# Prompt mixing phase: PSUM row placement of the odd heads in the chunked scan, with the evacuations that read it

A Trainium2 kernel in raw Bass, reviewed for correctness before it was run.

## The reference

~~~python
import math
import jax
import jax.numpy as jnp
from jax import lax
import numpy as np
D_MODEL = 1024
BATCH = 1
SEQ = 1024
DEPTH = 1
DEC_BATCH = 8
DEC_SEQ = 16
PAST_LEN = 256
CHUNK = 64
N_META = 16
Q_BLOCK = 128
RWKV_HEAD_DIM = 64
RWKV_WIDTH = D_MODEL // 2
RWKV_HEADS = RWKV_WIDTH // RWKV_HEAD_DIM
DECAY_LORA = 64
AAA_LORA = 64
GATE_LORA = 128
DECAY_SCALE = 0.6065306597126334
V_HEAD = 64
MLA_WIDTH = D_MODEL - RWKV_WIDTH
MLA_HEADS = MLA_WIDTH // V_HEAD
Q_LORA = 384
KV_LORA = 256
QK_NOPE = 64
QK_ROPE = 32
ATTN_SCALE = (QK_NOPE + QK_ROPE) ** -0.5
ROPE_THETA = 10000.0
MIX_WIDTH = RWKV_WIDTH + MLA_WIDTH
C_RWKV = 3 * RWKV_WIDTH + DECAY_LORA + AAA_LORA + GATE_LORA
C_MLA = Q_LORA + KV_LORA + QK_ROPE
C_IN = C_RWKV + C_MLA
D_FF = 4 * D_MODEL
LN_EPS = 1e-5
RMS_EPS = 1e-6
GN_EPS = 64e-5
DEEPNORM_ALPHA = (2.0 * DEPTH) ** 0.25
DEEPNORM_BETA = (8.0 * DEPTH) ** -0.25
NEG_INF = -1e30
kernel_name = 'hymba_rwkv7_mla_streaming_encoder_step'
def _layernorm(x, g, b):
    xf = x.astype(jnp.float32)
    mu = jnp.mean(xf, -1, keepdims=True)
    var = jnp.mean(jnp.square(xf - mu), -1, keepdims=True)
    return ((xf - mu) * lax.rsqrt(var + LN_EPS) * g + b).astype(x.dtype)
def _rmsnorm(x, g):
    xf = x.astype(jnp.float32)
    return (xf * lax.rsqrt(jnp.mean(xf * xf, -1, keepdims=True) + RMS_EPS) * g).astype(x.dtype)
def _rope_tables(pos):
    inv = ROPE_THETA ** (-jnp.arange(0, QK_ROPE, 2, dtype=jnp.float32) / QK_ROPE)
    ang = pos.astype(jnp.float32)[:, None] * inv[None, :]
    return jnp.cos(ang), jnp.sin(ang)
def _rope(x, cos, sin):
    half = QK_ROPE // 2
    x1, x2 = x[..., :half], x[..., half:]
    return jnp.concatenate([x1 * cos - x2 * sin, x1 * sin + x2 * cos], axis=-1).astype(x.dtype)
def _project(xn, shift_prev, w_in, mu_shift):
    p = jnp.einsum('bld,dc->blc', xn, w_in)
    pr, pm = p[..., :C_RWKV], p[..., C_RWKV:]
    prev = jnp.concatenate([shift_prev.astype(pr.dtype), pr[:, :-1]], axis=1)
    return pr + mu_shift * (prev - pr), pm, pr[:, -1:]
def _rwkv7(pr_s, s0, w_decay_up, decay_base, w_aaa_up, aaa_base, w_gate_up, k_k, k_a, r_k, gn_g, gn_b):
    f32 = jnp.float32
    p = pr_s.astype(f32)
    b, l, _ = p.shape
    W = RWKV_WIDTH
    o_ad = 3 * W + DECAY_LORA
    o_gd = o_ad + AAA_LORA
    r, k, v = p[..., :W], p[..., W:2 * W], p[..., 2 * W:3 * W]
    wd, ad, gd = p[..., 3 * W:o_ad], p[..., o_ad:o_gd], p[..., o_gd:]
    w = jnp.exp(-DECAY_SCALE * jax.nn.sigmoid(decay_base + jnp.tanh(wd) @ w_decay_up))
    a = jax.nn.sigmoid(aaa_base + ad @ w_aaa_up)
    g = jax.nn.sigmoid(gd) @ w_gate_up
    heads = lambda t: t.reshape(b, l, RWKV_HEADS, RWKV_HEAD_DIM)
    kk = heads(k * k_k)
    kk = kk / jnp.maximum(jnp.sqrt(jnp.sum(kk * kk, -1, keepdims=True)), 1e-12)
    kt = k * (1.0 + (a - 1.0) * k_a)
    tm = lambda t: jnp.moveaxis(t, 1, 0)
    xs = (tm(heads(r)), tm(heads(w)), tm(heads(kt)), tm(heads(v)), tm(kk), tm(heads(a)))
    def step(S, inp):
        r_t, w_t, k_t, v_t, kk_t, a_t = inp
        sa = jnp.einsum('bhij,bhj->bhi', S, -kk_t)
        S = S * w_t[..., None, :] + sa[..., :, None] * (kk_t * a_t)[..., None, :] + v_t[..., :, None] * k_t[..., None, :]
        return S, jnp.einsum('bhij,bhj->bhi', S, r_t)
    S, ys = lax.scan(step, s0.astype(f32), xs)
    y = jnp.moveaxis(ys, 0, 1)
    mu = jnp.mean(y, -1, keepdims=True)
    var = jnp.mean(jnp.square(y - mu), -1, keepdims=True)
    yn = ((y - mu) * lax.rsqrt(var + GN_EPS)).reshape(b, l, W) * gn_g + gn_b
    bonus = (jnp.sum(heads(r * kt * r_k), -1, keepdims=True) * heads(v)).reshape(b, l, W)
    return ((yn + bonus) * g).astype(pr_s.dtype), S
def _mla_q(pm, q_norm_g, w_qb, cos, sin):
    b, l, _ = pm.shape
    q = jnp.einsum('blr,rc->blc', _rmsnorm(pm[..., :Q_LORA], q_norm_g), w_qb)
    q = q.reshape(b, l, MLA_HEADS, QK_NOPE + QK_ROPE)
    return q[..., :QK_NOPE], _rope(q[..., QK_NOPE:], cos[None, :, None], sin[None, :, None])
def _mla_latent(pm, kv_norm_g, cos, sin):
    c = _rmsnorm(pm[..., Q_LORA:Q_LORA + KV_LORA], kv_norm_g)
    kr = _rope(pm[..., Q_LORA + KV_LORA:], cos[None], sin[None])
    return c, kr
def _mla_expand(c, w_kvb):
    b, l, _ = c.shape
    kv = jnp.einsum('blr,rc->blc', c, w_kvb).reshape(b, l, MLA_HEADS, QK_NOPE + V_HEAD)
    return kv[..., :QK_NOPE], kv[..., QK_NOPE:]
def _mla_attend(q_nope, q_rope, k_nope, k_rope, v, mask):
    s = jnp.einsum('bqhd,bkhd->bhqk', q_nope, k_nope) + jnp.einsum('bqhr,bkr->bhqk', q_rope, k_rope)
    s = s.astype(jnp.float32) * ATTN_SCALE
    if mask is not None:
        s = jnp.where(mask, s, NEG_INF)
    p = jax.nn.softmax(s, axis=-1).astype(v.dtype)
    return jnp.einsum('bhqk,bkhd->bqhd', p, v)
def _mla_prompt_attention(qn, qr, kn, kr, v, cid):
    b, l = qn.shape[0], qn.shape[1]
    seq = l - N_META
    meta_o = _mla_attend(qn[:, :N_META], qr[:, :N_META], kn[:, :N_META], kr[:, :N_META], v[:, :N_META], None)
    n_blk = seq // Q_BLOCK
    blocks = lambda t: jnp.moveaxis(t[:, N_META:].reshape((b, n_blk, Q_BLOCK) + t.shape[2:]), 1, 0)
    cq = cid[N_META:].reshape(n_blk, Q_BLOCK)
    def one_block(args):
        qn_i, qr_i, cq_i = args
        mask = cid[None, :] <= cq_i[:, None]
        return _mla_attend(qn_i, qr_i, kn, kr, v, mask)
    o = lax.map(one_block, (blocks(qn), blocks(qr), cq))
    o = jnp.moveaxis(o, 0, 1).reshape(b, seq, MLA_HEADS, V_HEAD)
    return jnp.concatenate([meta_o, o], axis=1)
def _merge(o_rw, o_at, mla_out_g, w_out):
    b, l = o_rw.shape[0], o_rw.shape[1]
    o_at = _rmsnorm(o_at.reshape(b, l, MLA_WIDTH), mla_out_g).astype(o_rw.dtype)
    return jnp.einsum('blc,cd->bld', jnp.concatenate([o_rw, o_at], axis=-1), w_out)
def _post(x, mix, ln1_g, ln1_b, w_up, w_down, ln2_g, ln2_b):
    h = _layernorm(DEEPNORM_ALPHA * x + mix, ln1_g, ln1_b)
    f = jnp.einsum('blf,fd->bld', jnp.square(jax.nn.relu(jnp.einsum('bld,df->blf', h, w_up))), w_down)
    return _layernorm(DEEPNORM_ALPHA * h + f, ln2_g, ln2_b)
def setup_inputs(seed: int = 0) -> dict:
    key = jax.random.key(seed)
    keys = jax.random.split(key, 40)
    def nrm(i, shape, scale=1.0):
        return scale * jax.random.normal(keys[i], shape, jnp.float32)
    Dp = DEPTH
    return {
        'x_prompt': nrm(0, (BATCH, SEQ, D_MODEL)),
        'x_sample': nrm(1, (DEC_BATCH, DEC_SEQ, D_MODEL)),
        'cache_mla_latent': nrm(2, (Dp, DEC_BATCH, PAST_LEN, KV_LORA)),
        'cache_mla_rope': nrm(3, (Dp, DEC_BATCH, PAST_LEN, QK_ROPE)),
        'state_rwkv': nrm(4, (Dp, DEC_BATCH, RWKV_HEADS, RWKV_HEAD_DIM, RWKV_HEAD_DIM), 0.1),
        'state_shift': nrm(5, (Dp, DEC_BATCH, 1, C_RWKV)),
        'meta_tokens': nrm(6, (N_META, D_MODEL)),
        'ln_in_g': 1.0 + nrm(7, (D_MODEL,), 0.05),
        'ln_in_b': nrm(8, (D_MODEL,), 0.02),
        'w_in': nrm(9, (Dp, D_MODEL, C_IN), D_MODEL ** -0.5),
        'mu_shift': jax.random.uniform(keys[10], (Dp, C_RWKV), jnp.float32),
        'w_decay_up': nrm(11, (Dp, DECAY_LORA, RWKV_WIDTH), DECAY_LORA ** -0.5),
        'decay_base': nrm(12, (Dp, RWKV_WIDTH), 0.5),
        'w_aaa_up': nrm(13, (Dp, AAA_LORA, RWKV_WIDTH), AAA_LORA ** -0.5),
        'aaa_base': nrm(14, (Dp, RWKV_WIDTH), 0.5),
        'w_gate_up': nrm(15, (Dp, GATE_LORA, RWKV_WIDTH), GATE_LORA ** -0.5),
        'k_k': 0.85 + nrm(16, (Dp, RWKV_WIDTH), 0.1),
        'k_a': 1.0 + nrm(17, (Dp, RWKV_WIDTH), 0.1),
        'r_k': nrm(18, (Dp, RWKV_WIDTH), 0.1),
        'gn_g': 1.0 + nrm(19, (Dp, RWKV_WIDTH), 0.05),
        'gn_b': nrm(20, (Dp, RWKV_WIDTH), 0.02),
        'q_norm_g': 1.0 + nrm(21, (Dp, Q_LORA), 0.05),
        'w_qb': nrm(22, (Dp, Q_LORA, MLA_HEADS * (QK_NOPE + QK_ROPE)), Q_LORA ** -0.5),
        'kv_norm_g': 1.0 + nrm(23, (Dp, KV_LORA), 0.05),
        'w_kvb': nrm(24, (Dp, KV_LORA, MLA_HEADS * (QK_NOPE + V_HEAD)), KV_LORA ** -0.5),
        'mla_out_g': 1.0 + nrm(25, (Dp, MLA_WIDTH), 0.05),
        'w_out': nrm(26, (Dp, MIX_WIDTH, D_MODEL), DEEPNORM_BETA * MIX_WIDTH ** -0.5),
        'ln1_g': 1.0 + nrm(27, (Dp, D_MODEL), 0.05),
        'ln1_b': nrm(28, (Dp, D_MODEL), 0.02),
        'w_up': nrm(29, (Dp, D_MODEL, D_FF), D_MODEL ** -0.5),
        'w_down': nrm(30, (Dp, D_FF, D_MODEL), DEEPNORM_BETA * D_FF ** -0.5),
        'ln2_g': 1.0 + nrm(31, (Dp, D_MODEL), 0.05),
        'ln2_b': nrm(32, (Dp, D_MODEL), 0.02),
    }
def reference(x_prompt, x_sample, cache_mla_latent, cache_mla_rope, state_rwkv, state_shift,
              meta_tokens, ln_in_g, ln_in_b, w_in, mu_shift, w_decay_up, decay_base, w_aaa_up,
              aaa_base, w_gate_up, k_k, k_a, r_k, gn_g, gn_b, q_norm_g, w_qb, kv_norm_g, w_kvb,
              mla_out_g, w_out, ln1_g, ln1_b, w_up, w_down, ln2_g, ln2_b):
    b_p, seq = x_prompt.shape[0], x_prompt.shape[1]
    b_s, dec_seq = x_sample.shape[0], x_sample.shape[1]
    meta = jnp.broadcast_to(meta_tokens.astype(x_prompt.dtype)[None], (b_p, N_META, D_MODEL))
    hp = _layernorm(jnp.concatenate([meta, x_prompt], axis=1), ln_in_g, ln_in_b)
    hs = _layernorm(x_sample, ln_in_g, ln_in_b)
    cos_p, sin_p = _rope_tables(jnp.arange(N_META + seq))
    cos_s, sin_s = _rope_tables(PAST_LEN + jnp.arange(dec_seq))
    cid_p = jnp.concatenate([jnp.full((N_META,), -1, jnp.int32), jnp.arange(seq, dtype=jnp.int32) // CHUNK])
    lat_p, rope_p, wkv_p, shift_p = [], [], [], []
    lat_s, rope_s, wkv_s, shift_s = [], [], [], []
    for l in range(DEPTH):
        rw = (w_decay_up[l], decay_base[l], w_aaa_up[l], aaa_base[l], w_gate_up[l],
              k_k[l], k_a[l], r_k[l], gn_g[l], gn_b[l])
        post = (ln1_g[l], ln1_b[l], w_up[l], w_down[l], ln2_g[l], ln2_b[l])
        pr, pm, last = _project(hp, jnp.zeros((b_p, 1, C_RWKV), hp.dtype), w_in[l], mu_shift[l])
        o_rw, s_fin = _rwkv7(pr, jnp.zeros((b_p, RWKV_HEADS, RWKV_HEAD_DIM, RWKV_HEAD_DIM), jnp.float32), *rw)
        qn, qr = _mla_q(pm, q_norm_g[l], w_qb[l], cos_p, sin_p)
        c_p, kr_p = _mla_latent(pm, kv_norm_g[l], cos_p, sin_p)
        kn, vv = _mla_expand(c_p, w_kvb[l])
        o_at = _mla_prompt_attention(qn, qr, kn, kr_p, vv, cid_p)
        hp = _post(hp, _merge(o_rw, o_at, mla_out_g[l], w_out[l]), *post)
        lat_p.append(c_p)
        rope_p.append(kr_p)
        wkv_p.append(s_fin.astype(x_prompt.dtype))
        shift_p.append(last)
        pr, pm, last = _project(hs, state_shift[l], w_in[l], mu_shift[l])
        o_rw, s_fin = _rwkv7(pr, state_rwkv[l], *rw)
        qn, qr = _mla_q(pm, q_norm_g[l], w_qb[l], cos_s, sin_s)
        c_s, kr_s = _mla_latent(pm, kv_norm_g[l], cos_s, sin_s)
        c_all = jnp.concatenate([cache_mla_latent[l].astype(c_s.dtype), c_s], axis=1)
        kr_all = jnp.concatenate([cache_mla_rope[l].astype(kr_s.dtype), kr_s], axis=1)
        kn, vv = _mla_expand(c_all, w_kvb[l])
        o_at = _mla_attend(qn, qr, kn, kr_all, vv, None)
        hs = _post(hs, _merge(o_rw, o_at, mla_out_g[l], w_out[l]), *post)
        lat_s.append(c_s)
        rope_s.append(kr_s)
        wkv_s.append(s_fin.astype(state_rwkv.dtype))
        shift_s.append(last)
    y_prompt = hp[:, N_META:]
    y_sample = hs
    return (y_prompt, y_sample,
            jnp.stack(lat_p), jnp.stack(rope_p), jnp.stack(wkv_p), jnp.stack(shift_p),
            jnp.stack(lat_s), jnp.stack(rope_s), jnp.stack(wkv_s), jnp.stack(shift_s))
_drawn_inputs = setup_inputs
def setup_inputs(seed=0):
    import zlib
    import numpy as np
    out = dict(_drawn_inputs(seed))
    spreads = {}
    factors = {'gn_g': 6.479, 'gn_b': 28.356, 'q_norm_g': 3.456, 'mla_out_g': 3.258, 'ln2_b': 2.747}
    for name, (base, spread) in spreads.items():
        noise = np.random.default_rng([zlib.crc32(name.encode()), seed]).standard_normal(out[name].shape)
        drawn = base * np.exp(spread * noise) if base else spread * noise
        out[name] = jnp.asarray(drawn.astype(out[name].dtype))
    for name, factor in factors.items():
        out[name] = (out[name] * factor).astype(out[name].dtype)
    return out
~~~

## The kernel before

This version passed the check below.

Parts that the change does not touch are left out, as marked.

~~~python
from contextlib import ExitStack
import numpy as np
import concourse.bass as bass
from concourse import mybir
F32 = mybir.dt.float32
F32R = mybir.dt.float32r
I32 = mybir.dt.int32
ALU = mybir.AluOpType
ACT = mybir.ActivationFunctionType
X = mybir.AxisListType.X
P = 128
D = 1024
KD = D // P
META = 16
SEQ = 1024
DEC_B, DEC_T = 8, 16
PAST = 256
SAMPLE = DEC_B * DEC_T
PROMPT = META + SEQ
TOKENS = PROMPT + SAMPLE
HEADS, HD = 8, 64
W = HEADS * HD
PAIRS = HEADS // 2
LORA = 64
C_RWKV = 3 * W + 2 * LORA + P
Q_LORA, KV_LORA, ROPE, NOPE = 384, 256, 32, 64
C_IN = C_RWKV + Q_LORA + KV_LORA + ROPE
QH = NOPE + ROPE
D_FF = 4 * D
ALPHA = 2.0 ** 0.25
LN_EPS, RMS_EPS, GN_EPS = 1e-5, 1e-6, 64e-5
DECAY = 0.6065306597126334
SCALE = QH ** -0.5
RSQRT_SEED = 0x5F3759DF
TILES = [(0, META)] + [(META + P * i, P) for i in range(SEQ // P + 1)]
LAST = len(TILES) - 1
class Semaphores:
    def __init__(self, nc, all_, prefix):
        self.nc, self.all, self.prefix, self.known = nc, all_, prefix, {}
    def __call__(self, name):
        if name not in self.known:
            self.known[name] = self.nc.alloc_semaphore(name=self.prefix + name)
# ... lines 43 to 69 left out
CH = C_IN // 8
N_CH = C_IN // CH
STRIP = 32
N_STRIP = P // STRIP
CS = CH // N_STRIP
EARLY = 2
META_W = 2
ORDER = list(range(1, META_W + 1)) + [0] + list(range(META_W + 1, LAST + 1))
NW = len(ORDER)
COLS = [P * (w - (w > META_W)) for w in range(NW)]
BATCHES = [(0, 1), (1, 2)] + [(w, w + 2) for w in range(2, NW, 2)]
RING = 4
# ... lines 82 to 89 left out
FIRST = first_pair()
def turned_after(c, w):
    return (c, w) == (1, 0) if w == 0 else c == 0 and w + 1 < NW
def phase_project(nc, io, M):
    with ExitStack() as ctx:
        def sb(name, shape, dt=F32):
            return ctx.enter_context(nc.sbuf_tensor(name, shape, dt))
        S = Semaphores(nc, io["semaphores"], "a_")
# ... lines 98 to 110 left out
        pT = [ctx.enter_context(nc.psum_tensor(f"a_pT{i}", [P, 4, P], F32)) for i in range(4)]
        pO = [ctx.enter_context(nc.psum_tensor(f"a_pO{i}", [P, 512], F32)) for i in range(4)]
# ... lines 113 to 389 left out
BLK = 3
N_BLK = (SEQ + SAMPLE) // (BLK * P)
N_TILE = BLK * N_BLK
NT = BLK * P
NF = D_FF // P
N_UNIT = NF * N_BLK
RAW = 4
def phase_mlp(nc, io):
    with ExitStack() as ctx:
        def sb(name, shape, dt=F32):
            return ctx.enter_context(nc.sbuf_tensor(name, shape, dt))
        S = Semaphores(nc, io["semaphores"], "c_")
# ... lines 402 to 415 left out
        pY = [ctx.enter_context(nc.psum_tensor(f"c_pY{i}", [P, 512], F32)) for i in range(2 * BLK)]
        pU = [ctx.enter_context(nc.psum_tensor(f"c_pU{i}", [P, 512], F32)) for i in range(2)]
# ... lines 418 to 423 left out
        LAST_WO_SHARED = 3
        LATE = 4
# ... lines 426 to 446 left out
        def _(sp):
# ... lines 448 to 507 left out
            for t in range(BLK):
                T = N_TILE - BLK + t
# ... lines 510 to 513 left out
        def _(pool):
            scaled = [0]
            def scale(T, kind):
                if T == 0:
                    pool.wait_ge(S("ln1_g_landed" if kind == "h1" else "ln2_g_landed"), 16)
# ... lines 519 to 540 left out
            for b in range(N_BLK):
                first, kind = (N_TILE - BLK, "h1") if b == 0 else (BLK * (b - 1), "y")
                for f in range(NF):
                    square(NF * b + f)
                    if 5 <= f < 5 + 2 * BLK:
                        T = first + (f - 5) // 2
# ... lines 547 to 622 left out
        def _(dve):
# ... lines 624 to 732 left out
            T = N_TILE - BLK
# ... lines 734 to 746 left out
        def _(pe):
            def turn(T, h1=False, units=(0, 1)):
                for i in units:
# ... lines 750 to 762 left out
                    last.then_inc(S("turned"), 1)
            def add_rows(t, lhs, hi, lo, first=False, final=False, banks_free=None):
                for half in range(2):
                    if banks_free:
# ... lines 767 to 770 left out
                return last
            def out_rows(T, k, banks_free=None):
                z, t = T // BLK % 2, T % BLK
                lhs = (zT_hi[z][:, k, P * t:P * (t + 1)], zT_lo[z][:, k, P * t:P * (t + 1)])
# ... lines 775 to 831 left out
            for b in range(N_BLK):
# ... lines 833 to 849 left out
                T = BLK * (b + 1)
# ... lines 851 to 884 left out
CHUNK = 64
HALF = -0.5 * DECAY
LEVELS = {META: 3, P: 5}
N_CONST = 6
C_LOWER, C_UPPER, C_UPPER_EQ, C_IDENT, C_UPPER_16, C_EQ_TWICE = range(N_CONST)
C_PAIR = C_LOWER
# ... lines 891 to 915 left out
ROWS_EARLY = (("k_k", W), ("k_a", W), ("r_k", W), ("gn_g", W), ("gn_b", W), ("kv_norm_g", KV_LORA), ("mla_out_g", W))
def mix_weights(sb):
    M = {
# ... lines 919 to 933 left out
def mix_weights_late(sb):
    M = {n: sb(f"m_{n}", [P, W]) for n in ("a", "kt", "gate", "bonus", "gate0", "bonus0", "zr", "SA")}
# ... lines 936 to 952 left out
SAMPLE_AHEAD = ("shift", "norm", "lora", "turn_lora", "key_squares", "key_norm", "lora_up", "decay", "keys", "products")
LATE = {True: ("mean", "keys", "latent_keys"),
# ... lines 955 to 1003 left out
def phase_mix_prompt(nc, io, M):
    with ExitStack() as ctx:
        def sb(name, shape, dt=F32):
            return ctx.enter_context(nc.sbuf_tensor(name, shape, dt))
        def psum(name, shape):
            return ctx.enter_context(nc.psum_tensor(name, shape, F32))
        S = Semaphores(nc, io["semaphores"], "b_")
# ... lines 1011 to 1020 left out
        KT, RT = sb("b_KT", [P, PAIRS, P]), sb("b_RT", [P, PAIRS, P])
# ... lines 1022 to 1026 left out
        IA, XA, F = (sb(f"b_{n}", [P, HEADS, CHUNK]) for n in ("IA", "XA", "F"))
        XC, QP = (sb(f"b_{n}", [P, 2, HEADS, CHUNK]) for n in ("XC", "QP"))
        X0, CM, QM, PM = XC[:, 0], XC[:, 1], QP[:, 0], QP[:, 1]
        zr, SA = M["zr"], M["SA"]
        state = sb("b_state", [P, PAIRS, HD])
        mixed = M["mixed"]
        ssq = sb("b_ssq", [P, 4])
# ... lines 1034 to 1040 left out
        OT = sb("b_OT", [P, PAIRS, P])
# ... lines 1042 to 1044 left out
        SC = psum("b_SC", [P, SEQ])
        O = psum("b_O", [P, PAIRS, P])
        ZY = psum("b_ZY", [P, 1024]).rearrange("p (g x k d) -> p g x k d", g=2, x=2, k=PAIRS)
        Z, Y = ZY[:, :, 0], ZY[:, :, 1]
        J = Jobs(S, [psum(f"b_R{i}", [P, 512]) for i in range(3)], "b")
        ident = M["const"][:, C_IDENT, :]
        upper, upper_eq = (M["const"][:, m, :] for m in (C_UPPER, C_UPPER_EQ))
        low_c, up_c = (M["const"][:, C_PAIR, CHUNK * m:CHUNK * m + CHUNK] for m in range(2))
        eq_c, twice_c = (M["const"][:, C_EQ_TWICE, CHUNK * m:CHUNK * m + CHUNK] for m in range(2))
        NP = len(TILES) - 1
        stat = sb("b_stat", [P, 80])
        n2, rk, t8, bs, mu8, v8, rs8, mm, rs, rsm = (stat[:, 8 * m:8 * m + 8] for m in range(10))
        mxc, nb = sb("b_mx", [P, 8]), sb("b_nb", [P, 8])
        ms, rs2, t2 = sb("b_ms", [P, 4]), sb("b_rs2", [P, 4]), sb("b_t2", [P, 4])
        den = sb("b_den", [P, 8])
        block = ctx.enter_context(nc.Block())
        def bc(ap8, n):
            return ap8[0:n, :].unsqueeze(2).to_broadcast([n, HEADS, HD])
        def rows_of(n, c):
            return slice(CHUNK * c, CHUNK * c + min(n, CHUNK))
        def by_pair(row):
            return row.rearrange("p (k g d) -> p g k d", k=PAIRS, g=2)
        def four(bank, n, rows=None):
            return bank[0:(n if rows is None else rows), 0:4 * n].rearrange("p (k n) -> p k n", k=4)
        def chunk_no(i, c_):
            return 0 if i == 0 else 2 * i - 1 + c_
        def wait_shifted(eng, i):
            if i >= EARLY:
                eng.wait_ge(S("shifted"), i + 1 - EARLY)
        def wait_rows(eng, i):
            if i >= EARLY:
                eng.wait_ge(S(f"pr_landed{i % 2}"), 16 * (i // 2))
        def key_jobs(i):
            return [list(range(j, min(j + 4, i + 1))) for j in range(1, i + 1, 4)]
        @block.tensor
        def _(pe):
            def times_state(out, lhs, R):
                for k in range(PAIRS):
                    for g in range(2):
                        r = slice(HD * g, HD * g + HD)
                        last = pe.matmul(out[R, g, k, :], lhs[r, k, R], state[r, k, :],
                                         start=False, stop=True, skip_group_check=True)
                return last
            def gram(i, jobs, n):
                m = min(n, CHUNK)
                banks = [J.fill(pe, (i, jobs, 0)), spare if jobs == "A" else J.fill(pe, (i, jobs, 1))]
                for x, (lhs, rhs) in enumerate(grams[jobs]):
                    for k in range(PAIRS):
                        for ck in range(1 if n < P else 2):
                            C = rows_of(n, ck)
                            for g in range(2):
                                r, at = slice(HD * g, HD * g + HD), CHUNK * (PAIRS * x + k)
                                ends[g] = pe.matmul(banks[g][C, at:at + m], lhs[r, k, C], rhs[r, k, C],
                                                    start=True, stop=True)
                J.filled(ends[0])
# ... lines 1100 to 1103 left out
            spare = O[:, :, :].rearrange("p k n -> p (k n)")
            grams = {"A": [(KT, BT)], "XC": [(BTn, KT), (khT, KT)], "QP": [(khT, RT), (BT, RT)]}
            ends = [None, None]
            def both_chunks(i, name, v, n, lhs, rhs):
                m = min(n, CHUNK)
                bank = J.fill(pe, (i, name, v))
                for h in range(HEADS):
                    for ck in range(1 if n < P else 2):
                        C = rows_of(n, ck)
                        last = pe.matmul(bank[C, CHUNK * h:CHUNK * h + m], lhs[C, h, 0:m], rhs[C, h, 0:m],
                                         start=True, stop=True)
                J.filled(last)
            for step, i, v in schedule():
# ... lines 1117 to 1141 left out
                if step == "lora_up":
                    pe.wait_ge(S("laT_out"), i + 1)
                    J.wait_taken(pe, (i, "loraT"))
                    if i == 0:
                        pe.wait_ge(S("ones_set"), 1)
                    for name, lhs, rhs in (("dec", laT[:, 0, 0:n], M["wdec"]), ("aaa", laT[:, 1, 0:n], M["waaa"]),
                                           ("gate", lgT[:, 0:n], M["wgate"])):
                        bank = J.fill(pe, (i, name))
                        J.filled(pe.matmul(bank[0:n, :], lhs, rhs[:, :], start=True, stop=True))
                if step == "decay":
                    J.wait_taken(pe, (i, "dec"))
# ... lines 1153 to 1189 left out
                if step in ("turn_sides", "turn"):
                    if step == "turn" and i:
                        pe.wait_ge(S("q_ready"), i)
                        for g in range(2):
                            turns(("qT", g), lambda b: [(b[0:QH, k * n:k * n + n], q[0:n, 4 * g + k, :])
                                                        for k in range(4)])
                    for name, src in ((("KT", w_ex), ("RT", w_inc)) if step == "turn_sides" else (("khT", kt), ("BT", a))):
                        if name == "RT" and not i:
                            continue
                        pe.wait_ge(S(f"{name}_src"), i if name == "RT" else i + 1)
                        turns(name, lambda b: [(b[:, k * n:k * n + n], src[0:n, P * k:P * k + P]) for k in range(4)])
                chunks = range(1 if n < P else 2)
                if step == "grams":
                    pe.wait_ge(S("BTp_out"), i + 1)
                    for name in ("KT", "khT", "BT"):
                        J.wait_taken(pe, (i, name))
                    gram(i, "XC", n)
                    gram(i, "A", n)
                if step == "grams_q":
                    J.wait_taken(pe, (i, "RT"))
                    gram(i, "QP", n)
                if step == "through":
                    for g in range(2):
                        J.wait_taken(pe, (i, "XC", g))
                        if i:
                            J.wait_taken(pe, (i, "QP", g))
                    if i:
                        pe.wait_ge(S("zr_ready"), chunk_no(i, 0))
                    if i >= 2:
                        pe.wait_ge(S("y_out"), i - 1)
                    for out, lhs in ((Z, CM), (Y, QM)) if i else ((Z, CM),):
                        for h in range(HEADS):
                            for ck in chunks:
                                C = rows_of(n, ck)
                                pe.matmul(out[C, h % 2, h // 2, :], lhs[C, h, 0:min(n, CHUNK)], V[C, HD * h:HD * h + HD],
                                          start=lhs is CM and h < 2, stop=False, skip_group_check=True)
                if step == "newton_t":
                    if v:
                        J.wait_taken(pe, (i, "X", v - 1))
                    else:
                        J.wait_taken(pe, (i, "A", 0))
                        pe.wait_ge(S("A1_taken"), i + 1)
                        for g in range(2):
                            J.wait_taken(pe, (i, "XC", g))
                    both_chunks(i, "T", v, n, XA if v else X0, IA)
                if step == "newton_x":
                    J.wait_taken(pe, (i, "T", v))
                    both_chunks(i, "X", v, n, F, XA if v else X0)
                if step in ("scan_z", "scan_sa", "scan_s"):
                    m = chunk_no(i, v)
                    R = rows_of(n, v)
                if step == "scan_z":
                    if v == 0:
                        J.wait_taken(pe, (i, "X", LEVELS[n] - 1))
                    pe.wait_ge(S("state_ready"), m + 1)
                    if v == 1:
                        pe.wait_ge(S("y_part"), 2 * i - 1)
                    times_state(Z, KT, R).then_inc(S("z_ready"), 1)
                if step == "scan_sa":
                    bank_sa, bank = J.fill(pe, (i, "SA", v)), J.fill(pe, (i, "S", v))
                    for h in range(HEADS):
                        cols = slice(HD * h, HD * h + HD)
                        out = bank[HD * (h % 2):HD * (h % 2) + HD, HD * (h // 2):HD * (h // 2) + HD]
                        pe.matmul(out, kt[R, cols], p_[R, 2 * W + HD * h:2 * W + HD * h + HD],
                                  start=h < 2, stop=False, skip_group_check=True)
                    pe.wait_ge(S("zr_ready"), m + 1)
                    for h in range(HEADS):
                        last = pe.matmul(bank_sa[R, HD * h:HD * h + HD], XA[R, h, 0:min(n, CHUNK)],
                                         zr[R, HD * h:HD * h + HD], start=True, stop=True)
                    J.filled(last)
                    if i:
                        times_state(Y, RT, R).then_inc(S("y_state"), 1)
                if step == "scan_s":
                    J.wait_taken(pe, (i, "SA", v))
                    bank = J.banks[J.number[(i, "S", v)] % len(J.banks)]
                    for h in range(HEADS):
                        cols = slice(HD * h, HD * h + HD)
                        out = bank[HD * (h % 2):HD * (h % 2) + HD, HD * (h // 2):HD * (h // 2) + HD]
                        last = pe.matmul(out, a[R, cols], SA[R, cols], start=False, stop=True, skip_group_check=True)
                    J.filled(last)
                    if i:
                        pe.wait_ge(S("y_state"), m)
                        for h in range(HEADS):
                            last = pe.matmul(Y[R, h % 2, h // 2, :], PM[R, h, 0:CHUNK], SA[R, HD * h:HD * h + HD],
                                             start=False, stop=True, skip_group_check=True)
                        last.then_inc(S("y_part"), 1)
                if step == "score":
                    if v == 0:
                        for g in range(2):
                            J.wait_taken(pe, (i, ("qT", g)))
                        J.wait_taken(pe, (i, "kn"))
                        J.wait_taken(pe, (i, "cT"))
                        bank = J.fill(pe, (i, "sm"))
                        for h in range(HEADS):
                            last = pe.matmul(bank[0:n, META * h:META * h + META], qT[0:QH, h, 0:n], kTall[0:QH, h, 0:META],
                                             start=True, stop=True)
# ... lines 1286 to 1295 left out
                    for k0 in range(0, P * i, 512):
                        k1 = min(k0 + 512, P * i)
                        last = pe.matmul(SC[:, k0:k1], qT[:, v, :], kTall[:, v, META + k0:META + k1],
                                         start=True, stop=True)
# ... lines 1300 to 1334 left out
        def _(sp):
            def load(i):
                t0, n = TILES[i]
                if i >= EARLY:
                    sp.wait_ge(S("state_ready"), chunk_no(i - 1, 0) + 1)
                    sp.wait_ge(S("bonus_ready"), i - 1)
                    sp.dma_start(pr[i % 2][0:n, :], io["p"][1 + t0:1 + t0 + n, :]).then_inc(S(f"pr_landed{i % 2}"), 16)
                    for name in ("KT", "RT", "khT", "BT"):
                        if (i - 1, name) in J.number:
                            J.wait_filled(sp, (i - 1, name))
# ... lines 1345 to 1386 left out
            sp.wait_ge(S("state_ready"), chunk_no(NP - 1, 1) + 2)
            sp.dma_start(io["o_state_p"].rearrange("(g p) v -> p g v", p=P), state[:, :, :]).then_inc(S("state_stored"), 16)
            sp.wait_ge(S("state_stored"), 16)
            sp.wait_ge(S("c_stored"), 16 * NP)
# ... lines 1391 to 1395 left out
        def _(pool):
            step = Steps(pool, S("pool_step"))
            for s, i, v in schedule():
# ... lines 1399 to 1405 left out
                if s == "turn" and i:
                    pool.wait_ge(S("q_ready"), i)
                    if i >= 2:
# ... lines 1409 to 1411 left out
                        pool.wait_ge(S("past_set"), i - 1)
                    pool.memset(kTall[QH:QH + 1, :, t0 + CHUNK:t0 + P], 1.0).then_inc(S("later_set"), 1)
                    pool.wait_ge(S("later_set"), i)
                if s == "squares":
# ... lines 1416 to 1462 left out
                if s == "variance":
                    pool.wait_ge(S("yn_ready"), i)
                    pool.tensor_tensor(zr[:, :], zr[:, :], M["gn_g"][:, :], ALU.mult).then_inc(S("yg_ready"), 1)
        @block.scalar
        def _(act):
            for s, i, v in schedule(scalar=True):
# ... lines 1469 to 1491 left out
                if s == "lora":
                    wait_shifted(act, i)
                    act.activation(la[0:n, :], p_[0:n, 3 * W:3 * W + LORA], ACT.Tanh).then_inc(S("la_ready"), 1)
                    act.activation(lg[0:n, :], p_[0:n, 3 * W + 2 * LORA:C_RWKV], ACT.Tanh, scale=0.5)\
                       .then_inc(S("lg_tanh"), 1)
                    act.wait_ge(S("lg_tanh"), i + 1)
                    act.activation(lg[0:n, :], lg[0:n, :], ACT.Copy, scale=0.5, bias=0.5).then_inc(S("la_ready"), 1)
                if s == "turn_lora":
                    bank = J.take(act, (i, "loraT"))
# ... lines 1501 to 1503 left out
                if s == "lora_up":
# ... lines 1505 to 1510 left out
                    for name, dst in (("dec", td), ("aaa", a)):
                        bank = J.take(act, (i, name))
                        J.taken(act.activation(dst[0:n, :], bank[0:n, :], ACT.Tanh, scale=0.5), (i, name))
                    bank = J.take(act, (i, "gate"))
                    J.taken(act.activation(gate[0:n, :], bank[0:n, :], ACT.Copy), (i, "gate"))
                if s == "decay":
                    if i == 1:
                        J.wait_filled(act, (0, "KT"))
                        act.wait_ge(S("BT_src"), 1)
                    bank = J.take(act, (i, "inc"))
                    inc, inv, ex, col = (0, 1, 2, 4 if i == 0 else 3) if i < NP else (5, 6, 7, 4)
                    act.activation(w_inc[0:n, :], bank[0:n, :], ACT.Exp, scale=HALF, bias=M["cvec"][0:n, inc:inc + 1])\
                       .then_inc(S("winc_ready"), 1)
                    J.taken(act.activation(w_inv[0:n, :], bank[0:n, :], ACT.Exp, scale=-HALF,
                                           bias=M["cvec"][0:n, inv:inv + 1]), (i, "inc"))
                    bank = J.take(act, (i, "ex"))
                    J.taken(act.activation(w_ex[0:n, :], bank[0:n, :], ACT.Exp, scale=HALF,
                                           bias=M["cvec"][0:n, ex:ex + 1]), (i, "ex"))
                    bank = J.take(act, (i, "total"))
                    to, m = (wl, 2) if i < NP else (M["wl"], DEC_B)
                    J.taken(act.activation(to[:, :, :], bank[:, 0:PAIRS * m].rearrange("p (g c) -> p g c", g=PAIRS), ACT.Exp,
                                           scale=HALF, bias=M["cvec"][:, col:col + 1]), (i, "total"))
                if s == "key_squares":
                    act.wait_ge(S("kk0_ready"), i + 1)
# ... lines 1535 to 1545 left out
                if s == "turn_sides":
                    bank = J.take(act, (i, "KT"))
                    J.taken(act.activation(KT[:, :, 0:n], four(bank, n, P), ACT.Copy), (i, "KT"))
                if s == "turn":
                    bank = J.take(act, (i, "BT"))
                    act.activation(BT[:, :, 0:n], four(bank, n, P), ACT.Copy).then_inc(S("BTp_out"), 1)
                    J.taken(act.activation(BTn[:, :, 0:n], four(bank, n, P), ACT.Copy, scale=-1.0), (i, "BT"))
                    act.wait_ge(S("BTp_out"), i + 1)
                if s == "newton_x":
                    bank, m = J.take(act, (i, "X", v)), min(n, CHUNK)
                    J.taken(act.activation(XA[0:n, :, 0:m], heads(bank[0:n, :])[:, :, 0:m], ACT.Copy), (i, "X", v))
                if s == "scan_z":
                    m = chunk_no(i, v)
                    R = rows_of(n, v)
                    act.wait_ge(S("z_ready"), m + 1)
                    if v == 0 and i >= 2:
                        act.wait_ge(S("rw_out"), i - 1)
                    act.activation(by_pair(zr[R, :]), Z[R], ACT.Copy, scale=-1.0).then_inc(S("zr_ready"), 1)
                if s == "scan_s" and v == 1:
                    act.wait_ge(S("y_part"), 2 * i)
                    act.activation(by_pair(SA[:, :]), Y, ACT.Copy).then_inc(S("y_out"), 1)
                if s == "mean":
                    act.wait_ge(S("yc_ready"), i)
                    act.activation(SA[:, :], zr[:, :], ACT.Square).then_inc(S("ysq_ready"), 1)
                if s == "score" and v == 0:
                    bank = J.take(act, (i, "sm"))
                    J.taken(act.activation(sm[:, :, :], bank[:, 0:P].rearrange("p (h m) -> p h m", h=HEADS), ACT.Copy),
                            (i, "sm"))
                if s == "score":
                    m = HEADS * (i - 1) + v
                    act.wait_ge(S("nb_ready"), m + 1)
                    if v >= 2:
                        J.wait_filled(act, (i, ("PT", v - 2, len(key_jobs(i)) - 1)))
                    if v == 0 and i >= 2:
                        act.wait_ge(S("den_ready"), i - 1)
                    act.activation(Pb[v % 2][:, 0:P * i], SC[:, 0:P * i], ACT.Exp, scale=SCALE, bias=nb[:, v:v + 1],
                                   accum_out=rs[:, v:v + 1]).then_inc(S("exp_done"), 1)
                    act.activation(pm[:, v, :], sm[:, v, :], ACT.Exp, scale=SCALE, bias=nb[:, v:v + 1],
                                   accum_out=rsm[:, v:v + 1]).then_inc(S("expm_done"), 1)
                if s == "weights":
# ... lines 1586 to 1601 left out
                if s == "finish":
                    J.wait_taken(act, (i, "OT"))
                    act.wait_ge(S("kk_ready"), min(i + 3, NP + 1))
                    act.activation(tmp[0:n, :], mixed[:, W:2 * W], ACT.Square, accum_out=ssq[:, 2:3])\
                       .then_inc(S("osq_ready"), 1)
                    act.wait_ge(S("osq_ready"), i)
        @block.vector
        def _(dve):
            step = Steps(dve, S("dve_step"))
            dve.memset(laT[LORA:LORA + 1, :, :], 1.0).then_inc(S("ones_set"), 1)
            for s, i, v in schedule(vector=True):
# ... lines 1613 to 1669 left out
                if s == "latent_keys" and i == 0:
                    dve.memset(qT[QH:QH + 1, :, 0:CHUNK], -1e30).then_inc(S("first_set"), 1)
                    dve.memset(qT[QH:QH + 1, :, CHUNK:P], 0.0).then_inc(S("first_set"), 1)
                    for m in (CM, QM, PM):
                        step(dve.memset(m, 0.0))
                    for m in (IA, X0):
                        for ck in range(2):
                            R = rows_of(P, ck)
                            step(dve.tensor_copy(m[R, :, :], ident[R, R].unsqueeze(1).to_broadcast([CHUNK, HEADS, CHUNK])))
                    dve.memset(state[:, :, :], 0.0).then_inc(S("state_ready"), 1)
                if s == "latent_keys":
                    bank = J.take(dve, (i, "kn"))
# ... lines 1682 to 1687 left out
                if s == "turn_sides" and i:
                    bank = J.take(dve, (i, "RT"))
                    J.taken(dve.tensor_copy(RT[:, :, 0:n], four(bank, n, P)), (i, "RT"))
                if s == "turn":
                    if i:
# ... lines 1693 to 1696 left out
                    J.taken(dve.tensor_copy(khT[:, :, 0:n], four(bank, n, P)), (i, "khT"))
                m = min(n, CHUNK)
                if s in ("grams", "grams_q"):
                    for name, dst, mask in ((("XC", XC, up_c), ("A", IA, low_c)) if s == "grams" else (("QP", QP, eq_c),)):
# ... lines 1701 to 1714 left out
                            if (name, g) == ("A", 1):
                                last.then_inc(S("A1_taken"), 1)
                            else:
                                J.taken(last, (i, name, g))
                if s == "newton_t":
                    bank = J.take(dve, (i, "T", v))
                    J.taken(dve.scalar_tensor_tensor(F[0:n, :, 0:m], heads(bank[0:n, :])[:, :, 0:m], -1.0,
                                                     twice_c[0:n, 0:m].unsqueeze(1).to_broadcast([n, HEADS, m]),
                                                     ALU.mult, ALU.add), (i, "T", v))
                if s == "scan_sa":
                    R = rows_of(n, v)
                    bank = J.take(dve, (i, "SA", v))
                    J.taken(dve.tensor_copy(SA[R, :], bank[R, :]), (i, "SA", v))
                if s == "scan_s":
                    m = chunk_no(i, v)
                    if v == 0:
                        J.wait_taken(dve, (i, "total"))
                    bank = J.take(dve, (i, "S", v))
                    J.taken(dve.tensor_tensor(state[:, :, :], state[:, :, :],
                                              bank[:, 0:PAIRS * HD].rearrange("p (g v) -> p g v", g=PAIRS), ALU.add),
                            (i, "S", v))
                    J.wait_taken(dve, (i, "S", v))
                    dve.tensor_tensor(state[:, :, :], state[:, :, :],
                                      wl[:, :, v:v + 1].to_broadcast([P, PAIRS, HD]), ALU.mult)\
                       .then_inc(S("state_ready"), 1)
                    dve.wait_ge(S("state_ready"), m + 2)
                if s == "mean":
                    dve.wait_ge(S("y_out"), i)
                    step(dve.tensor_reduce(mu8[:, :], heads(SA[:, :]), X, ALU.add))
                    step(dve.tensor_scalar(mu8[:, :], mu8[:, :], 1.0 / HD, None, ALU.mult))
                    dve.tensor_tensor(heads(zr[:, :]), heads(SA[:, :]), bc(mu8, n), ALU.subtract)\
                       .then_inc(S("yc_ready"), 1)
                if s == "variance":
                    dve.wait_ge(S("ysq_ready"), i)
                    step(dve.tensor_reduce(v8[:, :], heads(SA[:, :]), X, ALU.add))
                    step(dve.tensor_scalar(v8[:, :], v8[:, :], 1.0 / HD, GN_EPS, ALU.mult, ALU.add))
                    rsqrt(dve, step, rs8[:, :], v8[:, :], t8[:, :])
                    dve.tensor_tensor(heads(zr[:, :]), heads(zr[:, :]), bc(rs8, n), ALU.mult).then_inc(S("yn_ready"), 1)
                if s == "gate_out":
                    dve.wait_ge(S("yg_ready"), i)
                    dve.wait_ge(S("bonus_ready"), i + 1)
                    step(dve.tensor_tensor(zr[:, :], zr[:, :], bonus[:, :], ALU.add))
                    if i == 1:
                        dve.wait_ge(S("vbd_ready"), 16 * HEADS)
                    else:
                        dve.wait_ge(S("mix_stored"), 16 * (i - 1))
                    J.wait_taken(dve, (i, "gate"))
                    dve.tensor_tensor(mixed[:, 0:W], zr[:, :], gate[:, :], ALU.mult).then_inc(S("rw_out"), 1)
                if s == "score":
                    m = HEADS * (i - 1) + v
# ... lines 1765 to 1788 left out
KEYS = PAST + DEC_T
LEVELS_S = 3
SIDE = 2 * DEC_T
N_SIDE = P // SIDE
# ... lines 1793 to 1819 left out
def phase_mix_sample(nc, io, M):
    with ExitStack() as ctx:
        def sb(name, shape, dt=F32):
            return ctx.enter_context(nc.sbuf_tensor(name, shape, dt))
        def psum(name, shape):
            return ctx.enter_context(nc.psum_tensor(name, shape, F32))
        S = Semaphores(nc, io["semaphores"], "s_")
        B, T = DEC_B, DEC_T
        pr, table = M["pr"], M["table"]
        ctxT = sb("s_ctxT", [P, 2, HEADS, B, T])
        td, tmp = sb("s_td", [P, W]), M["zr"]
        a, kt, gate, bonus, wl = M["a"], M["kt"], M["gate"], M["bonus"], M["wl"]
        w_inc, w_inv, w_ex = (M["prev"][:, W * m:W * m + W] for m in range(3))
        BT, khT = (sb(f"s_{n}T", [P, PAIRS, P]) for n in ("B", "kh"))
        KR = sb("s_KR", [P, 2, PAIRS, P])
        KT, RT = KR[:, 0], KR[:, 1]
        BTn = td[:, :].rearrange("p (k n) -> p k n", k=PAIRS)
        IA, X0, XA, F, CM, QM, PT = (sb(f"s_{n}", [P, HEADS, SIDE]) for n in ("IA", "X0", "XA", "F", "CM", "QM", "PT"))
        zs, SA = w_ex, w_inv
        zyT = sb("s_zyT", [P, PAIRS, 2, P])
        flat = M["ring"][:, :, :].rearrange("p a d -> p (a d)")
        spread = [flat[:, 5 * D:6 * D].rearrange("p (h e d) -> p h e d", h=HEADS, e=2), sb("s_SAs", [P, HEADS, 2, HD])]
        state = sb("s_state", [P, PAIRS, B, HD])
        mixed, ssq = M["mixed"], sb("s_ssq", [P, 4])
        last_y, last_z, last_bonus, last_gate = M["SA"], M["zr"], M["bonus0"], M["gate0"]
# ... lines 1845 to 1865 left out
        Y, Z = psum("s_Y", [P, 512]), psum("s_Z", [P, 512])
        J = Jobs(S, [psum(f"s_R{i}", [P, 512]) for i in range(6)], "s")
# ... lines 1868 to 1891 left out
        def _(pe):
# ... lines 1893 to 1897 left out
            for step, v in sample_steps("tensor"):
# ... lines 1899 to 1994 left out
                if step == "pick":
                    J.wait_taken(pe, "KT")
                    J.wait_taken(pe, "RT")
                    pe.wait_ge(S("state_landed"), 16 * PAIRS)
                    for m in range(2):
# ... lines 2000 to 2016 left out
                if step == "scan_sa":
                    J.wait_taken(pe, ("X", LEVELS_S - 1))
                    pe.wait_ge(S("zr_ready"), 1)
                    bank = J.fill(pe, "SA")
                    for h in range(HEADS):
# ... lines 2022 to 2025 left out
                if step == "scan_y":
                    J.wait_taken(pe, "SA")
                    for h in range(HEADS):
                        for j in range(N_SIDE):
# ... lines 2030 to 2064 left out
                if step == "values":
                    for m in range(B):
                        J.wait_taken(pe, ("ctx", m))
                    O = J.fill(pe, "O")
# ... lines 2069 to 2124 left out
        def _(act):
            for s, v in sample_steps("scalar"):
# ... lines 2127 to 2168 left out
                if s == "pick_turn":
                    act.wait_ge(S("z_done"), 1)
                    act.activation(zs[:, :], Z[:, :], ACT.Copy, scale=-1.0).then_inc(S("zr_ready"), 1)
                if s == "newton_x":
                    bank = J.take(act, ("X", v))
# ... lines 2174 to 2194 left out
                if s == "values":
                    act.wait_ge(S("o_ready"), 1)
                    act.wait_ge(S("last_stored"), 16)
                    O = J.banks[J.number["O"] % len(J.banks)]
# ... lines 2199 to 2203 left out
        def _(dve):
            step = Steps(dve, S("dve_step"))
            for s, v in sample_steps("vector"):
# ... lines 2207 to 2266 left out
                if s == "scan_sa":
                    bank = J.take(dve, "SA")
                    J.taken(dve.tensor_copy(SA[:, :], bank[:, :]), "SA")
                    J.wait_taken(dve, "SA")
                if s == "scan_y":
                    dve.tensor_tensor(spread[1][:, :, :, :], spread_of(SA[:, :]), by_parity, ALU.mult)\
# ... lines 2273 to 2305 left out
def constants():
# ... lines 2307 to 2333 left out
    pos = np.concatenate([np.arange(PROMPT), np.tile(PAST + np.arange(DEC_T), DEC_B)]).astype(np.float32)
# ... lines 2335 to 2340 left out
OUTS = {
# ... lines 2342 to 2347 left out
SCRATCH = {"h": (TOKENS, D), "p": (TOKENS + 1, C_IN), "prev": (SAMPLE, C_RWKV), "mix": (SEQ + SAMPLE, D)}
def build(nc, io):
# ... lines 2350 to 2354 left out
    with ExitStack() as ctx:
        def sb(name, shape, dt=F32):
            return ctx.enter_context(nc.sbuf_tensor(name, shape, dt))
        M = mix_weights(sb)
# ... lines 2359 to 2363 left out
def kernel(**inputs):
# ... lines 2365 to 2379 left out
    io = {n: nc.dram_tensor(n, a.shape, F32, kind="ExternalInput").ap() for n, a in arrays.items()}
    io.update({n: nc.dram_tensor(n, shape, F32, kind="ExternalOutput").ap() for n, shape in OUTS.items()})
    io.update({n: nc.dram_tensor(f"scratch_{n}", shape, F32, kind="Internal").ap() for n, shape in SCRATCH.items()})
# ... lines 2383 to 2388 left out
~~~

## The change

The chunked scan works on 64-token chunks and on head pairs, and each 64-by-64 matmul uses one quarter of the PE array. The change sends the odd heads' Z, Y and SA results to the opposite half of the PSUM partitions, so neighbouring even and odd heads use different column tiles and can overlap. A helper `out_rows(n, c, g)` gives the placement for full tiles and leaves the 16-token meta tile as it was. The ScalarE and VectorE copies are split by head parity and move the rows back, so `zr` and `SA` keep their old layout in SBUF.

~~~diff
--- before.py
+++ after.py
@@ -1061,8 +1061,10 @@
         def bc(ap8, n):
             return ap8[0:n, :].unsqueeze(2).to_broadcast([n, HEADS, HD])
         def rows_of(n, c):
             return slice(CHUNK * c, CHUNK * c + min(n, CHUNK))
+        def out_rows(n, c, g):
+            return rows_of(n, c ^ g if n == P else c)
         def by_pair(row):
             return row.rearrange("p (k g d) -> p g k d", k=PAIRS, g=2)
         def four(bank, n, rows=None):
             return bank[0:(n if rows is None else rows), 0:4 * n].rearrange("p (k n) -> p k n", k=4)
@@ -1077,13 +1079,13 @@
         def key_jobs(i):
             return [list(range(j, min(j + 4, i + 1))) for j in range(1, i + 1, 4)]
         @block.tensor
         def _(pe):
-            def times_state(out, lhs, R):
+            def times_state(out, lhs, n, c):
                 for k in range(PAIRS):
                     for g in range(2):
                         r = slice(HD * g, HD * g + HD)
-                        last = pe.matmul(out[R, g, k, :], lhs[r, k, R], state[r, k, :],
+                        last = pe.matmul(out[out_rows(n, c, g), g, k, :], lhs[r, k, rows_of(n, c)], state[r, k, :],
                                          start=False, stop=True, skip_group_check=True)
                 return last
             def gram(i, jobs, n):
                 m = min(n, CHUNK)
@@ -1220,9 +1222,9 @@
                     for out, lhs in ((Z, CM), (Y, QM)) if i else ((Z, CM),):
                         for h in range(HEADS):
                             for ck in chunks:
                                 C = rows_of(n, ck)
-                                pe.matmul(out[C, h % 2, h // 2, :], lhs[C, h, 0:min(n, CHUNK)], V[C, HD * h:HD * h + HD],
+                                pe.matmul(out[out_rows(n, ck, h % 2), h % 2, h // 2, :], lhs[C, h, 0:min(n, CHUNK)], V[C, HD * h:HD * h + HD],
                                           start=lhs is CM and h < 2, stop=False, skip_group_check=True)
                 if step == "newton_t":
                     if v:
                         J.wait_taken(pe, (i, "X", v - 1))
@@ -1243,9 +1245,9 @@
                         J.wait_taken(pe, (i, "X", LEVELS[n] - 1))
                     pe.wait_ge(S("state_ready"), m + 1)
                     if v == 1:
                         pe.wait_ge(S("y_part"), 2 * i - 1)
-                    times_state(Z, KT, R).then_inc(S("z_ready"), 1)
+                    times_state(Z, KT, n, v).then_inc(S("z_ready"), 1)
                 if step == "scan_sa":
                     bank_sa, bank = J.fill(pe, (i, "SA", v)), J.fill(pe, (i, "S", v))
                     for h in range(HEADS):
                         cols = slice(HD * h, HD * h + HD)
@@ -1253,13 +1255,13 @@
                         pe.matmul(out, kt[R, cols], p_[R, 2 * W + HD * h:2 * W + HD * h + HD],
                                   start=h < 2, stop=False, skip_group_check=True)
                     pe.wait_ge(S("zr_ready"), m + 1)
                     for h in range(HEADS):
-                        last = pe.matmul(bank_sa[R, HD * h:HD * h + HD], XA[R, h, 0:min(n, CHUNK)],
+                        last = pe.matmul(bank_sa[out_rows(n, v, h % 2), HD * h:HD * h + HD], XA[R, h, 0:min(n, CHUNK)],
                                          zr[R, HD * h:HD * h + HD], start=True, stop=True)
                     J.filled(last)
                     if i:
-                        times_state(Y, RT, R).then_inc(S("y_state"), 1)
+                        times_state(Y, RT, n, v).then_inc(S("y_state"), 1)
                 if step == "scan_s":
                     J.wait_taken(pe, (i, "SA", v))
                     bank = J.banks[J.number[(i, "S", v)] % len(J.banks)]
                     for h in range(HEADS):
@@ -1269,9 +1271,9 @@
                     J.filled(last)
                     if i:
                         pe.wait_ge(S("y_state"), m)
                         for h in range(HEADS):
-                            last = pe.matmul(Y[R, h % 2, h // 2, :], PM[R, h, 0:CHUNK], SA[R, HD * h:HD * h + HD],
+                            last = pe.matmul(Y[out_rows(n, v, h % 2), h % 2, h // 2, :], PM[R, h, 0:CHUNK], SA[R, HD * h:HD * h + HD],
                                              start=False, stop=True, skip_group_check=True)
                         last.then_inc(S("y_part"), 1)
                 if step == "score":
                     if v == 0:
@@ -1559,12 +1561,17 @@
                     R = rows_of(n, v)
                     act.wait_ge(S("z_ready"), m + 1)
                     if v == 0 and i >= 2:
                         act.wait_ge(S("rw_out"), i - 1)
-                    act.activation(by_pair(zr[R, :]), Z[R], ACT.Copy, scale=-1.0).then_inc(S("zr_ready"), 1)
+                    for g in range(2):
+                        last = act.activation(by_pair(zr[R, :])[:, g], Z[out_rows(n, v, g), g], ACT.Copy, scale=-1.0)
+                    last.then_inc(S("zr_ready"), 1)
                 if s == "scan_s" and v == 1:
                     act.wait_ge(S("y_part"), 2 * i)
-                    act.activation(by_pair(SA[:, :]), Y, ACT.Copy).then_inc(S("y_out"), 1)
+                    act.activation(by_pair(SA[:, :])[:, 0], Y[:, 0], ACT.Copy)
+                    for c_ in range(2):
+                        last = act.activation(by_pair(SA[rows_of(n, c_), :])[:, 1], Y[out_rows(n, c_, 1), 1], ACT.Copy)
+                    last.then_inc(S("y_out"), 1)
                 if s == "mean":
                     act.wait_ge(S("yc_ready"), i)
                     act.activation(SA[:, :], zr[:, :], ACT.Square).then_inc(S("ysq_ready"), 1)
                 if s == "score" and v == 0:
@@ -1723,9 +1730,11 @@
                                                      ALU.mult, ALU.add), (i, "T", v))
                 if s == "scan_sa":
                     R = rows_of(n, v)
                     bank = J.take(dve, (i, "SA", v))
-                    J.taken(dve.tensor_copy(SA[R, :], bank[R, :]), (i, "SA", v))
+                    for g in range(2):
+                        last = dve.tensor_copy(by_pair(SA[R, :])[:, g], by_pair(bank[out_rows(n, v, g), :])[:, g])
+                    J.taken(last, (i, "SA", v))
                 if s == "scan_s":
                     m = chunk_no(i, v)
                     if v == 0:
                         J.wait_taken(dve, (i, "total"))
~~~

## The check

The check is the build for the chip, then a run in the instruction-level simulator with its race detector on. The run must end, and the outputs must be finite and agree with the reference within bounds. The ways it can end:

A. it passes
B. a data race: two accesses to the same memory (SBUF, PSUM or DRAM) that nothing orders, a PSUM bank conflict among them
C. a semaphore race: a wait that different increments can meet, or an increment or clear that is not ordered with a wait and can change what the wait sees
D. deadlock or hang: instructions wait on each other for ever, whether the build finds the cycle, the simulator stops, or the run times out
E. NaN or inf turns up in an output or on the way
F. wrong values: finite, but they differ from the reference by more than the check allows
G. a read of memory that was never written or still holds another tile's data, or an access out of bounds
H. the build refuses the kernel: no space, an operand or instruction that the hardware rules do not allow, or a check of the builder such as low-precision accumulation
I. the chip stops the program with an error

## The review, before the run

**Placement, writer against reader.** For `n == P`, `out_rows` gives half `c ^ g`.
- Z is seeded in `through` at `out[out_rows(n, ck, h % 2), h % 2, h // 2, :]`. `times_state` adds at `out_rows(n, c, g)`, and ScalarE reads `Z[out_rows(n, v, g), g]` into `zr[R]`. With v=0 and g=1, all three name rows 64:128 of bank 1.
- Y is written by `through`, `times_state(Y, RT, n, v)` and the `PM` matmul, all at half `v ^ g`. The final copy takes `Y[:, 0]` straight, and for g=1 it takes `Y[out_rows(n, c_, 1), 1]` into `SA[rows_of(n, c_), :]`. Both chunks swap back.
- The SA bank is written at `HD * h` in half `v ^ (h % 2)`. VectorE reads `by_pair(bank[out_rows(n, v, g), :])[:, g]`, columns `128k + 64g + d`, which is head `2k + g`. They match.
- For the meta tile the helper returns rows 0:16, as before.

**Written bits.** ZY has 1024 columns split with `g` outermost, so each parity owns one bank holding Z and Y. `start=lhs is CM and h < 2` gives four clearing matmuls on a full tile: bank 0 rows 0:64 and 64:128, then bank 1 rows 64:128 and 0:64. Every bank and quadrant is cleared once before any accumulation there. Y's first writes find clear bits and overwrite. SA matmuls each start and stop on disjoint columns.

**Row tiles meeting in one bank and quadrant.** The Trainium skill's PSUM page says two row tiles must not write one bank and quadrant together.
- In `through`, row tile ck writes half `ck ^ g` of bank g, so each bank half has one row tile.
- `times_state` uses row tile g in bank g. The SA bank sees only row tile v.
- The `PM` matmul uses row tile v where `times_state` used g, but `pe.wait_ge(S("y_state"), m)` separates them.
- `scan_z` at v=1 still waits for `y_part` at `2 * i - 1`.
- From `through` to `scan_z` at v=0, the pairs that can conflict are the old ones with the odd half mirrored; nothing new appears.

**Semaphore counts.** `z_ready`, `zr_ready`, `y_state`, `y_part`, `y_out` and the SA `taken` event still rise once per step. For i=1 the chunks are m=1 and 2: `zr_ready` reaches 3, and `through` of tile 2 waits for `chunk_no(2, 0)` = 3. That tile waits for `y_out >= 1`, the count tile 1 leaves.

**Buffers in flight.** In `scan_sa` and `scan_s`, PE writes Y only after `zr_ready` reaches `m + 1`, so both Z reads are over. The next `through` waits for `y_out`, covering all three Y reads. The SA bank stays owned until `J.taken(last, ...)`. `SA` and `zr` regions are unchanged as unions, so their older waits still cover them.

**Least trusted place.** Two ScalarE copies, three ScalarE copies and two VectorE copies now carry a single increment on `last`. This needs an earlier instruction on an engine to be finished when a later one signals. The PSUM page calls these queues strict FIFO. In the version that passed, `w_inc` and `w_inv` both read the `inc` bank, and only the second marks it taken. The split copies write disjoint columns or rows and do not read each other, so no same-engine read-after-write arises.

**Hardware rules.** The copies read partitions 64:128 and write 0:64, or the reverse. Starts are 0 or 64, counts are 64, and each has one PSUM input, so the rule about two SBUF inputs in different quadrants does not apply. Matmul operands still share partitions (`XA[R]`/`zr[R]`, `PM[R]`/`SA[R]`, `KT[r]`/`state[r]`). The PE positions row 64/column 0 and row 0/column 64 were both in use already, the latter by the S bank.

**Shapes, reads and numerics.** Both sides of each split copy are `[rows, 4, 64]`. Every row read was written in the same tile, including the 16 meta rows. The name `out_rows` also exists in `phase_mlp`, but in another function. Accumulation order per element is unchanged.

Chances: A 87%, B 5%, C 1%, D 1%, E 1%, F 2%, G 1%, H 2%, I 0%.

Forecast: A

## The result

The version passed the check. It also gave the right result on a Trainium2 chip.

## Which parts matter

Each of these was run through the same check:

- the change without its part at lines 1563 to 1727 (from `act.activation(by_pair(zr[R, :]), Z[R], ACT.Copy, scale=-1.0).then_inc`) of the kernel before: gave wrong values ("output 0 (1, 1024, 1024): relative error 6.510e-01 (under 2e-2 is asked for); farthest at (0, 21, 462): 1.5544569492340088 for -2.1950833797454834 / output 1 (8, 16, 1024): relative error 4.315e-06 (under 2e-2 is asked for); farthest at (0, 0, 444): 0.3824714720249176 for 0.3825201988220215 / output 2 (1, 1, 1040, 256): relative error 4.585e-07 (under 2e-2 is asked for); farthest at (0, 0, 296, 183): 2.0291571617126465 for 2.0291528701782227")

## Why

**Writers and readers share one map.** For full tiles, `return rows_of(n, c ^ g if n == P else c)` puts an odd head's chunk in the opposite half of the PSUM partitions.
- The Z and Y seeds, `times_state`, the SA matmuls and the `PM` matmul all write through it.
- The evacuations read through it, apart from the even heads' Y copy, whose rows do not move. They write back at the old rows, so `zr` and `SA` keep their old SBUF layout.
- The next contractions, `XA[R]` with `zr[R]` and `PM[R]` with `SA[R]`, therefore still find matching token rows.

**The partial run decides this point.** With the evacuations at lines 1563 to 1727 put back, output 0 had a relative error of 6.510e-01, against a bound of 2e-2. Counting tile 1, chunk 0:
- The old `Z[R]` reads rows 0:64 of both banks. In bank 1 those rows hold the odd heads' chunk 1, because 1 ^ 1 = 0, and only its seeded part.
- The old `bank[R, :]` takes the odd heads' columns from rows where this SA job did not write them.
- The old whole-Y copy hands the odd heads' two chunks over swapped.

All of these are finite, so wrong values are the expected outcome. The farthest element, row 21 of output 0, is token 37, which lies in chunk 0 of tile 1. The reported outputs 1 and 2 were at 4.315e-06 and 4.585e-07. The damage shown is in the prompt output, the one of the three that this scan feeds.

**Accumulation bits.** The `rearrange` of ZY puts `g` outermost over 1024 fp32 columns, so each parity owns one 512-column bank. `start=lhs is CM and h < 2` then clears bank 0 in halves 0 and 1, and bank 1 in halves 1 and 0, once each and before anything accumulates there. Had both parities shared a bank, head 1's clearing matmul for chunk 0 would have cleared bits under head 0's chunk 1 seed, and the next add would have overwritten it (not run).

**Row tiles on one bank half.**
- In `through`, row tile ck writes half `ck ^ g` of bank g, so one row tile serves each half.
- `times_state` and the `PM` matmul can differ in row tile on the same half. `pe.wait_ge(S("y_state"), m)` still stands between them.

**Split copies with one increment.** `zr_ready`, `y_out` and the SA taken event still rise once per step. For tile 1 the two chunks bring `zr_ready` to 3, which is what tile 2 waits for in `through`. An increment inside each loop would have let a waiter through early (not run). With one increment on `last`, PE's read of the even heads' columns of `zr` depends on the earlier ScalarE copy having finished. The race detector accepted that, and the chip gave the right result.

**What is not settled.** The three evacuations were removed together, so their separate effects are unknown. No run left out part of the PE writes. Nothing shown measures whether even and odd heads now overlap.

## On a chip

This version did run on a Trainium2 chip and gave the right result, so the question is mostly closed. Two row tiles of one tiling mode meeting in one PSUM bank and quadrant, the Trainium skill's PSUM page says, raise an error or give silently wrong sums. In the code, the placement keeps one row tile per bank half within `through`, and the `y_state` wait separates `times_state` from the `PM` matmul; the order of `through` before `times_state` is left as it was and is not traced here.

## The review in hindsight

The forecast was right. The deciding step was checking every writer of Z, Y and the SA bank against its reader under `c ^ g`, with rows and columns worked out. The partial run confirms that this pairing carries the result.

One argument was weaker than it looked. For the single increment on `last`, the review cited `w_inc` and `w_inv` reading the `inc` bank. That precedent covers only the release of a PSUM bank after two reads. The data written to `w_inc` has an increment of its own, `.then_inc(S("winc_ready"), 1)`. In the new code PE reads columns of `zr` written by the copy without an increment, which is a stronger requirement. "Strict FIFO" orders the queue and does not by itself say that an earlier write has landed. The review rightly called this its least trusted place, but what speaks for it is the passing race detector and the chip run.

## What to carry to other kernels

When a change moves where matmul results land in PSUM, list every writer and every evacuation of each bank and work out rows for both parities and both chunks; in the partial run here, evacuations left at the old rows gave finite wrong values. Recount which bank and quadrant each clearing matmul touches, since on trn2 the clear covers the whole bank on every quadrant written. When one copy becomes several with a single increment, check the release of the source and the readiness of the written data as two separate questions.
